# A change to a kernel

A Trainium2 kernel in Tile. Each change is traced through the code before it is run; then its result is given, and at the end why.

## The inputs

From the reference program:

~~~python
D_MODEL = 1024
BATCH = 1
SEQ = 256
DEPTH = 1
PLE_DIM = 256
EPS = 1e-6
ROPE_THETA = 500000.0
RET_THETA = 10000.0
BLOCK_Q = 128
CHUNK = 128
N_BRANCH = 4
LRU_WIDTH = D_MODEL
LRU_BLOCKS = 16
LRU_BLOCK = LRU_WIDTH // LRU_BLOCKS
CONV_WIDTH = 4
LRU_C = 8.0
DIFF_HEADS = 8
DIFF_DH = D_MODEL // (2 * DIFF_HEADS)
DIFF_ROT = DIFF_DH // 4
MLA_HEADS = 8
MLA_NOPE = 128
MLA_ROPE = 64
MLA_V = 128
MLA_Q_LORA = 3 * D_MODEL // 8
MLA_KV_LORA = D_MODEL // 4
RET_HEADS = 8
RET_DK = 64
RET_DV = 128
D_FF = 4 * D_MODEL
IN_SIZES = (LRU_WIDTH, LRU_WIDTH,
            DIFF_HEADS * 2 * DIFF_DH, DIFF_HEADS * 2 * DIFF_DH, DIFF_HEADS * 2 * DIFF_DH,
            MLA_Q_LORA, MLA_KV_LORA, MLA_ROPE,
            RET_HEADS * RET_DK, RET_HEADS * RET_DK, RET_HEADS * RET_DV, RET_HEADS * RET_DV,
            N_BRANCH * D_MODEL)
IN_OFFSETS = tuple(sum(IN_SIZES[:j]) for j in range(1, len(IN_SIZES)))
N_IN = sum(IN_SIZES)
kernel_name = 'hybrid_gated_bidir_encoder'
~~~

The reference program's inputs, by name, type and shape:

~~~text
x: float32 [1, 256, 1024]
p: float32 [1, 1, 256, 256]
norm1_g: float32 [1, 1024]
w_in: float32 [1, 1024, 12992]
gate_b: float32 [1, 4, 1024]
conv_w: float32 [1, 4, 1024]
conv_b: float32 [1, 1024]
lru_wa: float32 [1, 2, 16, 64, 64]
lru_ba: float32 [1, 2, 1024]
lru_wx: float32 [1, 2, 16, 64, 64]
lru_bx: float32 [1, 2, 1024]
lru_lambda: float32 [1, 2, 1024]
diff_q_g: float32 [1, 64]
diff_k_g: float32 [1, 64]
diff_lam: float32 [1, 4, 64]
diff_sub_g: float32 [1, 128]
mla_qa_g: float32 [1, 384]
mla_wuq: float32 [1, 384, 1536]
mla_kva_g: float32 [1, 256]
mla_wukv: float32 [1, 256, 2048]
mla_q_g: float32 [1, 192]
mla_k_g: float32 [1, 192]
ret_gn_g: float32 [1, 128]
w_br_a: float32 [1, 1024, 1024]
w_br_b: float32 [1, 1024, 1024]
w_br_c: float32 [1, 1024, 1024]
w_br_d: float32 [1, 1024, 1024]
w_out: float32 [1, 1024, 1024]
norm2_g: float32 [1, 1024]
w_ff1: float32 [1, 1024, 4096]
w_ff2: float32 [1, 4096, 1024]
norm3_g: float32 [1, 1024]
w_ple_gate: float32 [1, 1024, 1024]
w_ple_proj: float32 [1, 256, 1024]
~~~

## The kernel

This version passes the check below.

~~~python
from contextlib import ExitStack
import concourse.bass as bass
import concourse.tile as tile
from concourse import mybir
from concourse.masks import make_identity
from concourse._compat import with_exitstack
F32 = mybir.dt.float32
F32R = mybir.dt.float32r
AF = mybir.ActivationFunctionType
ALU = mybir.AluOpType
AX = mybir.AxisListType
P = 128
S = 256
D = 1024
EPS = 1e-6
LAM_INIT = 0.8 - 0.6
N4, N2, NR = 13, 9, 5
O_AX, O_AG, O_BQ, O_BK, O_BV = 0, 1024, 2048, 3072, 4096
O_CQ, O_CKV, O_DQ, O_DK, O_DV, O_DG, O_G = 5120, 5504, 5824, 6336, 6848, 7872, 8896
def _plan():
    plan = []
    def A(name, k_rows, n0, nn, r0=0):
        for k0 in range(0, k_rows, 512):
            plan.append((name, r0 + k0, min(512, k_rows - k0), n0, nn, 'a'))
    def B(name, n0, nn):
        for c in range(n0, n0 + nn, 256):
            plan.append((name, 0, 1024, c, 256, 'b'))
    B('w_in', O_AX, 2048)
    for n0, nn in ((O_BQ, 3072), (O_DQ, 3072)):
        for c in range(n0, n0 + nn, 512):
            A('w_in', 1024, c, 512)
    A('w_in', 1024, O_CQ, 384)
    A('w_in', 1024, O_CKV, 320)
    for hp in range(4):
        A('mla_wuq', 384, 384 * hp, 384)
        A('mla_wukv', 256, 512 * hp, 512)
    B('w_in', O_G, 4096)
    for n in 'abcd':
        B('w_br_' + n, 0, 1024)
    for name, k_rows in (('w_out', 1024), ('w_ff2', 4096), ('w_ple_gate', 1024), ('w_ple_proj', 256)):
        for c in (0, 512):
            A(name, k_rows, c, 512)
    B('w_ff1', 0, 4096)
    return plan
def _offsets():
    offs, n = {}, 0
    for e in _plan():
        offs[e[:1] + e[1:2] + e[3:4]] = (n, e)
        n += e[2] * e[4]
    return offs, n
def _pack_weights(w):
    import numpy as np
    offs, n = _offsets()
    flat = np.empty(n, np.float32)
    for o, (name, r0, rows, n0, nn, mode) in offs.values():
        v = w[name][0][r0:r0 + rows, n0:n0 + nn].reshape(rows // P, P, nn)
        if mode == 'a':
            v = v.transpose(1, 0, 2)
        else:
            v = v.reshape(rows // P, P, nn // P, P).transpose(1, 2, 0, 3)
        flat[o:o + rows * nn] = v.reshape(-1)
    return flat
_COLS = (('norm1_g', 8), ('conv_w', 32), ('conv_b', 8), ('lru_ba', 16), ('lru_bx', 16), ('lru_lambda', 16),
         ('mla_qa_g', 3), ('mla_kva_g', 2), ('norm2_g', 8), ('norm3_g', 8), ('gate_b', 32), ('diff_sub_g', 1),
         ('ret_gn_g', 1), ('mla_q_g', 1), ('mla_k_g', 1), ('diff_q_g', 1), ('diff_k_g', 1))
_COL = {}
for _n, _k in _COLS:
    _COL[_n] = sum(_COL_k for _COL_n, _COL_k in _COLS[:len(_COL)])
N_COL = sum(k for _, k in _COLS)
O_GR, O_LAM, O_ROPE = N_COL, N_COL + 320, N_COL + 576
N_PAR = N_COL + 576 + 576
def _pack_params(w):
    import numpy as np
    out = np.empty((P, N_PAR), np.float32)
    for name, k in _COLS:
        v = np.asarray(w[name][0])
        if name in ('diff_q_g', 'diff_k_g'):
            v = np.concatenate([np.ones(16, np.float32), v[16:]] * 2)
        elif name in ('mla_q_g', 'mla_k_g'):
            v = v[:P]
        out[:, _COL[name]:_COL[name] + k] = v.reshape(k, P).T
    rows = []
    for dn, mn in (('diff_q_g', 'mla_q_g'), ('diff_k_g', 'mla_k_g')):
        d, m = np.asarray(w[dn][0])[:16], np.asarray(w[mn][0])[P:]
        rows += [d, m, d[8:], d[:8], m[32:], m[:32]]
    rows.append(np.asarray(w['diff_lam'][0]).reshape(-1))
    out[:, O_GR:O_ROPE] = np.concatenate(rows)[None, :]
    out[:, O_ROPE:] = _rope().reshape(2, P, 288).transpose(1, 0, 2).reshape(P, 576)
    return out
def _pack_lru(w):
    import numpy as np
    out = np.zeros((2, 2, P, 2, 4, P), np.float32)
    for y, name in enumerate(('lru_wa', 'lru_wx')):
        v = np.asarray(w[name][0]).reshape(2, 2, 4, 2, 64, 64)
        for e in range(2):
            out[:, :, 64 * e:64 * e + 64, y, :, 64 * e:64 * e + 64] = v[:, :, :, e].transpose(1, 0, 3, 2, 4)
    return out
def _rope():
    import numpy as np
    def tab(rot, theta):
        inv = np.float32(theta) ** (-np.arange(0, rot, 2, dtype=np.float32) / np.float32(rot))
        ang = np.arange(S, dtype=np.float32)[:, None] * inv.astype(np.float32)[None, :]
        c, s = np.cos(ang).astype(np.float32), np.sin(ang).astype(np.float32)
        return [c, c, -s, s]
    return np.concatenate(tab(16, 500000.0) + tab(64, 500000.0) + tab(64, 10000.0), axis=1).astype(np.float32)
def _decay():
    import numpy as np
    lg = np.log1p(-np.exp2(-5.0 - np.arange(8, dtype=np.float64)))
    i = np.arange(S, dtype=np.float64)
    dist = np.abs(i[:, None] - i[None, :]).reshape(2, P, S).transpose(1, 0, 2)
    return np.ascontiguousarray(np.exp(lg[None, :, None, None] * dist[:, None]).astype(np.float32))
def _pack(w):
    import numpy as np
    return {'x': np.asarray(w['x']), 'weights': _pack_weights(w), 'params': _pack_params(w), 'lru': _pack_lru(w),
            'pT': np.ascontiguousarray(np.asarray(w['p'])[0, 0].T.reshape(2, P, S).transpose(1, 0, 2)),
            'decay': _decay()}
@with_exitstack
def encoder_kernel(ctx: ExitStack, tc: tile.TileContext, a, out, dbg=None):
    nc = tc.nc
    MULT, ADD, SUB, MAX = ALU.mult, ALU.add, ALU.subtract, ALU.max
    const = ctx.enter_context(tc.tile_pool(name="const", bufs=1))
    ring = ctx.enter_context(tc.tile_pool(name="ring", bufs=4))
    psacc = ctx.enter_context(tc.tile_pool(name="psacc", bufs=4, space=bass.MemoryType.PSUM))
    psmm = ctx.enter_context(tc.tile_pool(name="psmm", bufs=4, space=bass.MemoryType.PSUM))
    small = ctx.enter_context(tc.tile_pool(name="small", bufs=4))
    def acc_bank():
        return psacc.tile([P, 512], F32, tag="acc", name="acc")
    def mm_bank():
        return psmm.tile([P, 512], F32, tag="mm", name="mm")
    def tt(o, x, y, op):
        nc.vector.tensor_tensor(out=o, in0=x, in1=y, op=op)
    def stt(o, x, s, y, op0, op1):
        nc.vector.scalar_tensor_tensor(out=o, in0=x, scalar=s, in1=y, op0=op0, op1=op1)
    def act(o, x, f, **kw):
        nc.scalar.activation(o, x, f, **kw)
    def mm(o, lhsT, rhs, start, stop):
        nc.tensor.matmul(o, lhsT=lhsT, rhs=rhs, start=start, stop=stop)
    def transpose(o, x):
        nc.tensor.transpose(o, x, ident[:x.shape[0], :x.shape[0]])
    def split(hi, lo, src):
        act(hi, src, AF.Copy)
        tt(lo, src, hi.bitcast(F32), SUB)
    def split_scaled(hi, lo, src, col):
        act(hi, src, AF.Copy, scale=col)
        stt(lo, src, col, hi.bitcast(F32), MULT, SUB)
    xs = const.tile([P, 2, D], F32, name="xs")
    for t in range(2):
        nc.sync.dma_start(xs[:, t, :], a['x'][0, t * P:(t + 1) * P, :])
    ident = const.tile([P, P], F32, name="ident")
    make_identity(nc, ident)
    eps = const.tile([P, 4], F32, name="eps")
    for j, v in enumerate((EPS, 64 * EPS, 192 * EPS, 1e-33)):
        nc.vector.memset(eps[:, j:j + 1], v)
    par = const.tile([P, N_PAR], F32, name="par")
    nc.sync.dma_start(par, a['params'])
    def c1(name, j=0):
        return par[:, _COL[name] + j:_COL[name] + j + 1]
    gr = par[:, O_GR:O_LAM].rearrange("p (j c w) -> p j c w", j=2, c=2)
    rope = par[:, O_ROPE:].rearrange("p (t w) -> p t w", t=2)
    lv = par[:, O_LAM:O_ROPE].rearrange("p (a b c) -> p a b c", a=2, b=2)
    rg = const.tile([P, 2, 2, 2, 80], F32, name="rg")
    for j in range(2):
        for cs in range(2):
            for o, w, r0 in ((0, 16, 16 * cs), (16, 64, 32 + 64 * cs)):
                g = gr[:, j, cs, o:o + w].unsqueeze(1).to_broadcast([P, 2, w])
                tt(rg[:, j, cs, :, o:o + w], rope[:, :, r0:r0 + w], g, MULT)
    lamp = const.tile([P, 2, 64], F32, name="lamp")
    tt(lamp, lv[:, :, 0, :], lv[:, :, 1, :], MULT)
    lams = const.tile([P, 4], F32, name="lams")
    nc.vector.tensor_reduce(out=lams[:, 0:2], in_=lamp, axis=AX.X, op=ADD)
    act(lams[:, 0:2], lams[:, 0:2], AF.Exp)
    stt(lams[:, 2:3], lams[:, 1:2], -LAM_INIT, lams[:, 0:1], ADD, SUB)
    neglam = lams[:, 2:3]
    subg = const.tile([P, 1], F32, name="subg")
    nc.vector.tensor_scalar(out=subg, in0=c1('diff_sub_g'), scalar1=1.0 - LAM_INIT, scalar2=None, op0=MULT)
    lamc = par[:, _COL['lru_lambda']:_COL['lru_lambda'] + 16]
    sp = const.tile([P, 2, 16], F32, name="sp")
    spt = const.tile([P, 4, 16], F32, name="spt")
    y_, s_, z_, q_ = (spt[:, j, :] for j in range(4))
    act(y_, lamc, AF.Abs)
    act(y_, y_, AF.Exp, scale=-1.0)
    nc.vector.tensor_scalar(out=s_, in0=y_, scalar1=2.0, scalar2=None, op0=ADD)
    nc.vector.reciprocal(s_, s_)
    tt(s_, s_, y_, MULT)
    tt(z_, s_, s_, MULT)
    nc.vector.tensor_scalar(out=q_, in0=z_, scalar1=1.0 / 19, scalar2=None, op0=MULT)
    for n in (17, 15, 13, 11, 9, 7, 5, 3):
        stt(q_, q_, 1.0 / n, z_, ADD, MULT)
    stt(q_, q_, 1.0, s_, ADD, MULT)
    nc.vector.tensor_scalar(out=y_, in0=lamc, scalar1=-1.0, scalar2=0.0, op0=MULT, op1=MAX)
    stt(y_, q_, 2.0, y_, MULT, ADD)
    nc.vector.tensor_scalar(out=sp[:, 0, :], in0=y_, scalar1=8.0, scalar2=None, op0=MULT)
    nc.vector.tensor_scalar(out=sp[:, 1, :], in0=y_, scalar1=-8.0, scalar2=None, op0=MULT)
    nhalf = const.tile([P, 16], F32, name="nhalf")
    nc.vector.memset(nhalf, -0.5)
    def rsqrt(v, scale, bias, e):
        nc.gpsimd.tensor_scalar(out=v, in0=v, scalar1=scale, scalar2=bias, op0=MULT, op1=ADD)
        nc.gpsimd.tensor_tensor(out=v, in0=v, in1=e, op=ALU.pow)
    def e2(n):
        return nhalf[:, :2 * n].rearrange("p (t n) -> p t n", t=2)
    xTh = const.tile([P, 8, S], F32R, name="xTh")
    xTl = const.tile([P, 8, S], F32R, name="xTl")
    def norm_to_T(src, gname, t, scratch):
        st = small.tile([P, 2], F32, tag="nst", name="nst")
        xn = scratch()
        act(xn, src, AF.Square, accum_out=st[:, 0:1])
        act(st[:, 1:2], st[:, 0:1], AF.Sqrt, scale=1.0 / D, bias=eps[:, 0:1])
        nc.vector.reciprocal(st[:, 1:2], st[:, 1:2])
        nc.vector.tensor_scalar(out=xn, in0=src, scalar1=st[:, 1:2], scalar2=None, op0=MULT)
        for k4 in range(2):
            ps = mm_bank()
            for k in range(4):
                transpose(ps[:, k * P:(k + 1) * P], xn[:, (4 * k4 + k) * P:(4 * k4 + k + 1) * P])
            for k in range(4):
                kk = 4 * k4 + k
                split_scaled(xTh[:, kk, t * P:(t + 1) * P], xTl[:, kk, t * P:(t + 1) * P],
                             ps[:, k * P:(k + 1) * P], c1(gname, kk))
    offs, _ = _offsets()
    def load(name, r0, n0):
        o, (_, _, rows, _, nn, mode) = offs[name, r0, n0]
        sz = rows * nn // P
        raw = ring.tile([P, 2048], F32, tag="raw", name="raw", bufs=3)
        nc.sync.dma_start(raw[:, :sz], a['weights'][o:o + rows * nn].rearrange("(p c) -> p c", c=sz))
        return raw
    def pieces(raw, o, n):
        hi = ring.tile([P, 1024], F32R, tag="hi", name="hi", bufs=NR)
        lo = ring.tile([P, 1024], F32R, tag="lo", name="lo", bufs=NR)
        split(hi[:, :n], lo[:, :n], raw[:, o:o + n])
        return hi, lo
    def a_mode(xh, xl, name, KT, n0, nn, toks=(0, 1)):
        ps = [acc_bank()[:, :nn] for _ in toks]
        for k0 in range(0, KT, 4):
            kc = min(4, KT - k0)
            with tc.high_priority():
                raw = load(name, k0 * P, n0)
            for p0 in range(0, kc, 2):
                kp = min(2, kc - p0)
                with tc.high_priority():
                    hi, lo = pieces(raw, p0 * nn, kp * nn)
                for o, t in zip(ps, toks):
                    ck = slice(t * P, (t + 1) * P)
                    for j in range(kp):
                        k = k0 + p0 + j
                        w = slice(j * nn, (j + 1) * nn)
                        mm(o, xh(k)[:, ck], hi[:, w], k == 0, False)
                        mm(o, xh(k)[:, ck], lo[:, w], False, False)
                        mm(o, xl(k)[:, ck], hi[:, w], False, k == KT - 1)
        return ps
    def b_mode(xh, xl, name, n0):
        ps = acc_bank().rearrange("p (f s) -> p f s", s=S)
        with tc.high_priority():
            raw = load(name, 0, n0)
        for f in range(2):
            with tc.high_priority():
                hi, lo = pieces(raw, f * 1024, 1024)
            for k in range(8):
                w = slice(k * P, (k + 1) * P)
                mm(ps[:, f, :], hi[:, w], xh(k), k == 0, False)
                mm(ps[:, f, :], hi[:, w], xl(k), False, False)
                mm(ps[:, f, :], lo[:, w], xh(k), False, k == 7)
        return ps
    W_in = 'w_in'
    xh = lambda k: xTh[:, k, :]
    xl = lambda k: xTl[:, k, :]
    with tc.tile_pool(name="br", bufs=1) as br:
        def tmp4(name, dt=F32):
            return br.tile([P, 1024], dt, tag="tmp4", name=name, bufs=N4)
        def tmp2(name, dt=F32):
            return br.tile([P, 512], dt, tag="tmp2", name=name, bufs=N2)
        for t in range(2):
            norm_to_T(xs[:, t, :], 'norm1_g', t, lambda: tmp4("xn"))
        merged = br.tile([P, 8, S], F32, name="merged")
        def yhl():
            yh = br.tile([P, 8, S], F32R, tag="yh", name="yh", bufs=1)
            yl = br.tile([P, 8, S], F32R, tag="yl", name="yl", bufs=1)
            return yh, yl
        def merge(i, yh, yl, wname):
            for f2 in range(4):
                g = br.tile([P, 2, S], F32, tag="gate", name="gate", bufs=2)
                ps = b_mode(xh, xl, W_in, O_G + i * D + f2 * 256)
                for f in range(2):
                    act(g[:, f, :], ps[:, f, :], AF.Sigmoid, bias=c1('gate_b', i * 8 + f2 * 2 + f))
                ps = b_mode(lambda k: yh[:, k, :], lambda k: yl[:, k, :], wname, f2 * 256)
                m = merged[:, 2 * f2:2 * f2 + 2, :]
                if i == 0:
                    tt(m, ps, g, MULT)
                else:
                    tt(g, ps, g, MULT)
                    tt(m, m, g, ADD)
        def a_in(f4):
            xc = tmp4("xc").rearrange("p (f s) -> p f s", s=S)
            for f2 in range(2):
                ps = b_mode(xh, xl, W_in, O_AX + f4 * 512 + f2 * 256)
                for f in range(2):
                    i = 2 * f2 + f
                    j = 4 * f4 + i
                    act(xc[:, i, :], ps[:, f, :], AF.Identity, scale=c1('conv_w', 16 + j), bias=c1('conv_b', j))
                    for w, o0, i0, n in ((0, 2, 0, 254), (1, 1, 0, 255), (3, 0, 1, 255)):
                        stt(xc[:, i, o0:o0 + n], ps[:, f, i0:i0 + n], c1('conv_w', 8 * w + j),
                            xc[:, i, o0:o0 + n], MULT, ADD)
            bds = []
            for d in range(2):
                b = tmp4("bd")
                nc.sync.dma_start(b, a['lru'][f4, d].rearrange("p y f n -> p (y f n)"))
                b = b.rearrange("p (y f n) -> p y f n", y=2, n=P)
                bds.append(b)
            return xc, bds
        def a_mix(f4, xc, bds, yh, yl):
            h0 = None
            for d in range(2):
                rr = tmp4("rr").rearrange("p (f s) -> p f s", s=S)
                ii = tmp4("ii").rearrange("p (f s) -> p f s", s=S)
                aa = tmp4("aa").rearrange("p (f s) -> p f s", s=S)
                for f2 in range(2):
                    for y, (dst, bn) in enumerate(((rr, 'lru_ba'), (ii, 'lru_bx'))):
                        ps = mm_bank().rearrange("p (f s) -> p f s", s=S)
                        for f in range(2):
                            mm(ps[:, f, :], bds[d][:, y, 2 * f2 + f, :], xc[:, 2 * f2 + f, :], True, True)
                        for f in range(2):
                            act(dst[:, 2 * f2 + f, :], ps[:, f, :], AF.Sigmoid,
                                bias=c1(bn, 8 * d + 4 * f4 + 2 * f2 + f))
                for j in range(4):
                    c = 8 * d + 4 * f4 + j
                    act(aa[:, j, :], rr[:, j, :], AF.Exp, scale=sp[:, 1, c:c + 1])
                    act(rr[:, j, :], rr[:, j, :], AF.Tanh, scale=sp[:, 0, c:c + 1])
                for f2 in range(2):
                    v = slice(2 * f2, 2 * f2 + 2)
                    sq = tmp2("sq").rearrange("p (f s) -> p f s", s=S)
                    act(sq, aa[:, v, :], AF.Square)
                    stt(rr[:, v, :], sq, 1.0, rr[:, v, :], ADD, MULT)
                tt(ii, ii, xc, MULT)
                act(rr, rr, AF.Sqrt, bias=eps[:, 3:4])
                tt(ii, ii, rr, MULT)
                first = 0 if d == 0 else S - 1
                nc.vector.memset(aa[:, :, first:first + 1], 0.0)
                ao, uo, ho = (x.rearrange("p f s -> p (f s)") for x in (aa, ii, rr))
                if d == 1:
                    ao, uo, ho = ao[:, ::-1], uo[:, ::-1], ho[:, ::-1]
                nc.vector.tensor_tensor_scan(out=ho, data0=ao, data1=uo, initial=0.0, op0=MULT, op1=ADD)
                if d == 0:
                    h0 = rr
            tt(rr, rr, h0, ADD)
            for f2 in range(2):
                ps = b_mode(xh, xl, W_in, O_AG + f4 * 512 + f2 * 256)
                gel = tmp2("gel").rearrange("p (f s) -> p f s", s=S)
                act(gel, ps, AF.Gelu_apprx_tanh)
                v = slice(2 * f2, 2 * f2 + 2)
                w = slice(4 * f4 + 2 * f2, 4 * f4 + 2 * f2 + 2)
                tt(gel, rr[:, v, :], gel, MULT)
                split(yh[:, w, :], yl[:, w, :], gel)
        def rope_rows(dst, src, C, Sn, half, shape):
            ta = tmp2("ropea")
            tb = tmp2("ropeb")
            n = 1
            for s in shape:
                n *= s
            if len(shape) == 3:
                ta, tb = (x[:, :n].rearrange("p (a b c) -> p a b c", a=shape[0], b=shape[1]) for x in (ta, tb))
            else:
                ta, tb = (x[:, :n].rearrange("p (a b) -> p a b", a=shape[0]) for x in (ta, tb))
            tt(ta, src, C, MULT)
            tt(tb[..., 0:half], src[..., half:2 * half], Sn[..., 0:half], MULT)
            tt(tb[..., half:2 * half], src[..., 0:half], Sn[..., half:2 * half], MULT)
            tt(dst, ta, tb, ADD)
        def pair_T(src):
            pt = mm_bank().rearrange("p (h s) -> p h s", s=S)
            for h in range(2):
                for t in range(2):
                    transpose(pt[:, h, t * P:(t + 1) * P], src(t, h))
            return pt
        def y_to_T(y, c, yh, yl, gcol):
            for h2 in range(2):
                pt = pair_T(lambda t, h: y[:, t, 2 * h2 + h, :])
                w = slice(4 * c + 2 * h2, 4 * c + 2 * h2 + 2)
                split_scaled(yh[:, w, :], yl[:, w, :], pt, gcol)
        def b_in(c):
            qT = tmp4("bqT").rearrange("p (h s) -> p h s", s=S)
            kT = tmp4("bkT").rearrange("p (h s) -> p h s", s=S)
            v = tmp4("bv").rearrange("p (t h e) -> p t h e", t=2, e=P)
            rq = None
            for j, (o0, dst) in enumerate(((O_BQ, qT), (O_BK, kT))):
                ps = a_mode(xh, xl, W_in, 8, o0 + 512 * c, 512)
                ss = small.tile([P, 2, 8], F32, tag=f"brs{j}", name="brs", bufs=2)
                xr = tmp4("bx").rearrange("p (t g e) -> p t g e", t=2, e=64)
                for t in range(2):
                    sq = tmp2("bsq")
                    act(sq, ps[t], AF.Square)
                    nc.vector.tensor_reduce(out=ss[:, t, :], in_=sq.rearrange("p (g e) -> p g e", e=64),
                                            axis=AX.X, op=ADD)
                    if j == 0:
                        act(xr[:, t], ps[t].rearrange("p (g e) -> p g e", e=64), AF.Copy)
                if j == 0:
                    rq = ss
                    rsqrt(ss, 1.0, 64 * EPS, e2(8))
                else:
                    rsqrt(ss, 1.0 / 64, EPS, e2(8))
                if j == 1:
                    for t in range(2):
                        tt(xr[:, t], ps[t].rearrange("p (g e) -> p g e", e=64),
                           ss[:, t, :].unsqueeze(2).to_broadcast([P, 8, 64]), MULT)
                xv = xr[:, :, :, 0:16]
                C = rg[:, j, 0, :, 0:16].unsqueeze(2).to_broadcast([P, 2, 8, 16])
                Sn = rg[:, j, 1, :, 0:16].unsqueeze(2).to_broadcast([P, 2, 8, 16])
                rope_rows(xv, xv, C, Sn, 8, (2, 8, 16))
                for h2 in range(2):
                    pt = pair_T(lambda t, h: xr[:, t, 4 * h2 + 2 * h:4 * h2 + 2 * h + 2, :]
                                .rearrange("p g e -> p (g e)"))
                    act(dst[:, 2 * h2:2 * h2 + 2, :], pt, AF.Copy, scale=c1(('diff_q_g', 'diff_k_g')[j]))
            ps = a_mode(xh, xl, W_in, 8, O_BV + 512 * c, 512)
            for t in range(2):
                act(v[:, t], ps[t].rearrange("p (h e) -> p h e", e=P), AF.Copy)
            return qT, kT, v, rq
        def b_mix(c, qT, kT, v, rq, yh, yl):
            y = tmp4("by").rearrange("p (t h e) -> p t h e", t=2, e=P)
            ss = small.tile([P, 2, 4], F32, tag="bss", name="bss", bufs=2)
            r1 = small.tile([P, 2, 4], F32, tag="br1", name="br1", bufs=2)
            for h in range(4):
                e = tmp4("be").rearrange("p (m t s) -> p m t s", t=2, m=2)
                sm = small.tile([P, 2, 2, 2], F32, tag="bsm", name="bsm")
                pm = [mm_bank().rearrange("p (t s) -> p t s", s=S) for _ in range(2)]
                for t in range(2):
                    for m in range(2):
                        w = slice(64 * m, 64 * m + 64)
                        mm(pm[m][:, t, :], qT[w, h, t * P:(t + 1) * P], kT[w, h, :], True, True)
                for m in range(2):
                    nc.vector.tensor_reduce(out=sm[:, 0, m, :], in_=pm[m], axis=AX.X, op=MAX, negate=True)
                    tt(sm[:, 0, m, :], sm[:, 0, m, :], rq[:, :, 2 * h + m], MULT)
                    for t in range(2):
                        act(e[:, m, t, :], pm[m][:, t, :], AF.Exp, scale=rq[:, t, 2 * h + m:2 * h + m + 1],
                            bias=sm[:, 0, m, t:t + 1], accum_out=sm[:, 1, m, t:t + 1])
                rs = small.tile([P, 2, 2], F32, tag="brs", name="brs")
                nc.vector.reciprocal(rs, sm[:, 1])
                nc.vector.tensor_copy(r1[:, :, h], rs[:, 0, :])
                stt(rs[:, 1, :], rs[:, 1, :], neglam, sm[:, 1, 0, :], MULT, MULT)
                for t in range(2):
                    stt(e[:, 0, t, :], e[:, 1, t, :], rs[:, 1, t:t + 1], e[:, 0, t, :], MULT, ADD)
                pt = pair_T(lambda t, k: e[:, 0, t, k * P:(k + 1) * P])
                aT = tmp2("baT").rearrange("p (k s) -> p k s", s=S)
                act(aT, pt, AF.Copy)
                po = mm_bank()[:, 0:256].rearrange("p (t e) -> p t e", e=P)
                for t in range(2):
                    for k in range(2):
                        mm(po[:, t, :], aT[:, k, t * P:(t + 1) * P], v[:, k, h, :], k == 0, k == 1)
                act(y[:, :, h, :], po, AF.Copy)
                sq = tmp2("bosq")[:, 0:256].rearrange("p (t e) -> p t e", e=P)
                act(sq, po, AF.Square)
                nc.vector.tensor_reduce(out=ss[:, :, h], in_=sq, axis=AX.X, op=ADD)
            tt(ss, ss, r1, MULT)
            tt(ss, ss, r1, MULT)
            rsqrt(ss, 1.0 / P, EPS, e2(4))
            tt(ss, ss, r1, MULT)
            tt(y, y, ss.unsqueeze(3).to_broadcast([P, 2, 4, P]), MULT)
            y_to_T(y, c, yh, yl, subg)
        def c_in():
            cs = [tmp4("cs") for _ in range(2)]
            sc = small.tile([P, 2, 4], F32, tag="csc", name="csc", bufs=1)
            for c0, n0, w, nn, j in ((0, O_CQ, 384, 384, 0), (384, O_CKV, 256, 320, 1)):
                ps = a_mode(xh, xl, W_in, 8, n0, nn)
                for t in range(2):
                    sq = tmp2("csq")
                    act(sq[:, :w], ps[t][:, :w], AF.Square, accum_out=sc[:, t, j:j + 1])
                    if j == 1:
                        act(sq[:, w:nn], ps[t][:, w:nn], AF.Square, accum_out=sc[:, t, 2:3])
                        act(cs[t][:, 640:704], ps[t][:, w:nn], AF.Copy)
                rsqrt(sc[:, :, j:j + 1], 1.0 / w, EPS, e2(1))
                for t in range(2):
                    nc.vector.tensor_scalar(out=cs[t][:, c0:c0 + w], in0=ps[t][:, :w], scalar1=sc[:, t, j:j + 1],
                                            scalar2=None, op0=MULT)
            cTh = br.tile([P, 5, S], F32R, name="cTh")
            cTl = br.tile([P, 5, S], F32R, name="cTl")
            for k in range(5):
                pt = mm_bank()[:, :S]
                for t in range(2):
                    transpose(pt[:, t * P:(t + 1) * P], cs[t][:, k * P:(k + 1) * P])
                g = c1('mla_qa_g', k) if k < 3 else c1('mla_kva_g', k - 3)
                split_scaled(cTh[:, k, :], cTl[:, k, :], pt, g)
            kpr = small.tile([P, 2, 64], F32, tag="kpr", name="kpr", bufs=1)
            for t in range(2):
                x = cs[t][:, 640:704]
                C, Sn = rg[:, 1, 0, t, 16:80], rg[:, 1, 1, t, 16:80]
                ta = tmp2("kpa")
                tt(ta[:, 0:64], x, C, MULT)
                tt(ta[:, 64:96], x[:, 32:64], Sn[:, 0:32], MULT)
                tt(ta[:, 96:128], x[:, 0:32], Sn[:, 32:64], MULT)
                tt(kpr[:, t, :], ta[:, 0:64], ta[:, 64:128], ADD)
            return cTh, cTl, sc, kpr
        def c_proj(hp, cTh, cTl, sc, kpr):
            qn = tmp2("cqn").rearrange("p (h s) -> p h s", s=S)
            kn = tmp2("ckn").rearrange("p (h s) -> p h s", s=S)
            pe = tmp2("cpe").rearrange("p (j s) -> p j s", s=S)
            v = tmp2("cv").rearrange("p (t h e) -> p t h e", t=2, e=P)
            rq = small.tile([P, 2, 2], F32, tag="crq", name="crq", bufs=4)
            rk = small.tile([P, 2, 2], F32, tag="crk", name="crk", bufs=2)
            ps = a_mode(lambda k: cTh[:, k, :], lambda k: cTl[:, k, :], 'mla_wuq', 3, 384 * hp, 384)
            qs = tmp4("cqs")[:, :768].rearrange("p (t h e) -> p t h e", t=2, h=2)
            for t in range(2):
                pv = ps[t].rearrange("p (h e) -> p h e", h=2)
                act(qs[:, t], pv, AF.Copy)
                sq = tmp2("cqsq")[:, :384].rearrange("p (h e) -> p h e", h=2)
                act(sq, pv, AF.Square)
                nc.vector.tensor_reduce(out=rq[:, t, :], in_=sq, axis=AX.X, op=ADD)
            rsqrt(rq, 1.0, 192 * EPS, e2(2))
            pp = tmp2("cpp").rearrange("p (j t h e) -> p j t h e", j=2, t=2, h=2)
            C = rg[:, 0, 0, :, 16:80].unsqueeze(2).to_broadcast([P, 2, 2, 64])
            Sn = rg[:, 0, 1, :, 16:80].unsqueeze(2).to_broadcast([P, 2, 2, 64])
            rope_rows(pp[:, 0], qs[:, :, :, 128:192], C, Sn, 32, (2, 2, 64))
            act(qn, pair_T(lambda t, h: qs[:, t, h, 0:128]), AF.Copy, scale=c1('mla_q_g'))
            ps = a_mode(lambda k: cTh[:, 3 + k, :], lambda k: cTl[:, 3 + k, :], 'mla_wukv', 2, 512 * hp, 512)
            pv = [x.rearrange("p (h c e) -> p h c e", h=2, c=2) for x in ps]
            for t in range(2):
                act(v[:, t], pv[t][:, :, 1, :], AF.Copy)
                sq = tmp2("cksq")[:, :256].rearrange("p (h e) -> p h e", h=2)
                act(sq, pv[t][:, :, 0, :], AF.Square)
                nc.vector.tensor_reduce(out=rk[:, t, :], in_=sq, axis=AX.X, op=ADD)
            tt(rk, rk, sc[:, :, 2:3].to_broadcast([P, 2, 2]), ADD)
            rsqrt(rk, 1.0 / 192, EPS, e2(2))
            ks = tmp2("cks").rearrange("p (t h e) -> p t h e", t=2, h=2)
            for t in range(2):
                tt(ks[:, t], pv[t][:, :, 0, :], rk[:, t, :].unsqueeze(2).to_broadcast([P, 2, P]), MULT)
                tt(pp[:, 1, t], kpr[:, t].unsqueeze(1).to_broadcast([P, 2, 64]),
                   rk[:, t, :].unsqueeze(2).to_broadcast([P, 2, 64]), MULT)
            act(kn, pair_T(lambda t, h: ks[:, t, h, :]), AF.Copy, scale=c1('mla_k_g'))
            act(pe, pair_T(lambda t, j: pp[:, j, t].rearrange("p h e -> p (h e)")), AF.Copy)
            return qn, kn, pe, v, rq
        def c_mix(hp, qn, kn, pe, v, rq, yh, yl):
            po = mm_bank().rearrange("p (h s) -> p h s", s=S)
            for h in range(2):
                w = slice(64 * h, 64 * h + 64)
                e = tmp2("ce").rearrange("p (t s) -> p t s", s=S)
                sm = small.tile([P, 2, 2], F32, tag="csm", name="csm")
                ps = mm_bank().rearrange("p (t s) -> p t s", s=S)
                for t in range(2):
                    ck = slice(t * P, (t + 1) * P)
                    mm(ps[:, t, :], qn[:, h, ck], kn[:, h, :], True, False)
                    mm(ps[:, t, :], pe[w, 0, ck], pe[w, 1, :], False, True)
                nc.vector.tensor_reduce(out=sm[:, :, 0], in_=ps, axis=AX.X, op=MAX, negate=True)
                tt(sm[:, :, 0], sm[:, :, 0], rq[:, :, h], MULT)
                for t in range(2):
                    act(e[:, t, :], ps[:, t, :], AF.Exp, scale=rq[:, t, h:h + 1], bias=sm[:, t, 0:1],
                        accum_out=sm[:, t, 1:2])
                nc.vector.reciprocal(sm[:, :, 1], sm[:, :, 1])
                for t in range(2):
                    nc.vector.tensor_scalar(out=e[:, t, :], in0=e[:, t, :], scalar1=sm[:, t, 1:2], scalar2=None,
                                            op0=MULT)
                eT = tmp2("ceT").rearrange("p (k s) -> p k s", s=S)
                act(eT, pair_T(lambda t, k: e[:, t, k * P:(k + 1) * P]), AF.Copy)
                for k in range(2):
                    mm(po[:, h, :], v[:, k, h, :], eT[:, k, :], k == 0, k == 1)
            split(yh[:, 2 * hp:2 * hp + 2, :], yl[:, 2 * hp:2 * hp + 2, :], po)
        def d_in():
            qk = []
            for j, o0 in enumerate((O_DQ, O_DK)):
                ps = a_mode(xh, xl, W_in, 8, o0, 512)
                xr = tmp4("dx").rearrange("p (t h e) -> p t h e", t=2, e=64)
                for t in range(2):
                    C = rope[:, t, 160:224].unsqueeze(1).to_broadcast([P, 8, 64])
                    Sn = rope[:, t, 224:288].unsqueeze(1).to_broadcast([P, 8, 64])
                    rope_rows(xr[:, t], ps[t].rearrange("p (h e) -> p h e", e=64), C, Sn, 32, (8, 64))
                dst = tmp4("dqk").rearrange("p (h s) -> p h s", s=S)
                for h4 in range(2):
                    pt = pair_T(lambda t, h: xr[:, t, 4 * h4 + 2 * h:4 * h4 + 2 * h + 2, :]
                                .rearrange("p g e -> p (g e)"))
                    act(dst[:, 2 * h4:2 * h4 + 2, :], pt, AF.Copy, scale=1.0 if j == 0 else 0.125)
                qk.append(dst)
            return qk
        def d_vg(c):
            v = tmp4("dv").rearrange("p (t h e) -> p t h e", t=2, e=P)
            sg = tmp4("dsg").rearrange("p (t h e) -> p t h e", t=2, e=P)
            dec = []
            for j in range(2):
                d = tmp4("dec").rearrange("p (h k s) -> p h k s", h=2, s=S)
                nc.sync.dma_start(d, a['decay'][:, 4 * c + 2 * j:4 * c + 2 * j + 2])
                dec.append(d)
            ps = a_mode(xh, xl, W_in, 8, O_DV + 512 * c, 512)
            for t in range(2):
                act(v[:, t], ps[t].rearrange("p (h e) -> p h e", e=P), AF.Copy)
            ps = a_mode(xh, xl, W_in, 8, O_DG + 512 * c, 512)
            for t in range(2):
                pv = ps[t].rearrange("p (h e) -> p h e", e=P)
                act(sg[:, t], pv, AF.Sigmoid)
                tt(sg[:, t], sg[:, t], pv, MULT)
            return v, sg, dec
        def d_mix(c, q, k_, v, sg, dec, yh, yl):
            y = tmp4("dy").rearrange("p (t h e) -> p t h e", t=2, e=P)
            mv = small.tile([P, 2, 4, 2], F32, tag="dmv", name="dmv", bufs=2)
            for h in range(4):
                w = slice(64 * (h % 2), 64 * (h % 2) + 64)
                g = 2 * c + h // 2
                ps = mm_bank().rearrange("p (k s) -> p k s", s=S)
                for k in range(2):
                    mm(ps[:, k, :], k_[w, g, k * P:(k + 1) * P], q[w, g, :], True, True)
                st = tmp2("dst").rearrange("p (k s) -> p k s", s=S)
                tt(st, ps, dec[h // 2][:, h % 2], MULT)
                po = mm_bank()[:, 0:256].rearrange("p (t e) -> p t e", e=P)
                for t in range(2):
                    for k in range(2):
                        mm(po[:, t, :], st[:, k, t * P:(t + 1) * P], v[:, k, h, :], k == 0, k == 1)
                act(y[:, :, h, :], po, AF.Copy)
                bn = small.tile([P, 2, 6], F32, tag="dbn", name="dbn")
                for t in range(2):
                    nc.vector.bn_stats(bn[:, t, :], y[:, t, h, :])
                    nc.vector.bn_aggr(mv[:, t, h, :], bn[:, t, :])
            rsqrt(mv[:, :, :, 1], 1.0, EPS, e2(4))
            for t in range(2):
                for h in range(4):
                    nc.vector.tensor_scalar(out=y[:, t, h, :], in0=y[:, t, h, :], scalar1=mv[:, t, h, 0:1],
                                            scalar2=mv[:, t, h, 1:2], op0=SUB, op1=MULT)
            tt(y, y, sg, MULT)
            y_to_T(y, c, yh, yl, c1('ret_gn_g'))
        def dump(n, yh, yl):
            if dbg is not None:
                dbg(nc, n, yh, yl)
        ai = [a_in(0), a_in(1)]
        yy = yhl()
        bi = [b_in(0)]
        a_mix(0, *ai[0], *yy)
        bi.append(b_in(1))
        a_mix(1, *ai[1], *yy)
        dump('a', *yy)
        merge(0, *yy, 'w_br_a')
        yy = yhl()
        ci = c_in()
        b_mix(0, *bi[0], *yy)
        cp = [c_proj(0, *ci)]
        b_mix(1, *bi[1], *yy)
        dump('b', *yy)
        merge(1, *yy, 'w_br_b')
        yy = yhl()
        for hp in range(1, 4):
            cp.append(c_proj(hp, *ci))
            c_mix(hp - 1, *cp[hp - 1], *yy)
        q, k_ = d_in()
        c_mix(3, *cp[3], *yy)
        dump('c', *yy)
        merge(2, *yy, 'w_br_c')
        yy = yhl()
        vg = [d_vg(0)]
        vg.append(d_vg(1))
        d_mix(0, q, k_, *vg[0], *yy)
        d_mix(1, q, k_, *vg[1], *yy)
        dump('d', *yy)
        merge(3, *yy, 'w_br_d')
        mTh, mTl = yhl()
        for f2 in range(4):
            w = slice(2 * f2, 2 * f2 + 2)
            split(mTh[:, w, :], mTl[:, w, :], merged[:, w, :])
        dump('m', mTh, mTl)
        for c in range(2):
            ps = a_mode(lambda k: mTh[:, k, :], lambda k: mTl[:, k, :], 'w_out', 8, 512 * c, 512)
            for t in range(2):
                o = xs[:, t, 512 * c:512 * c + 512]
                tt(o, ps[t], o, ADD)
    with tc.tile_pool(name="ff", bufs=1) as ff:
        pt = ff.tile([P, 2, S], F32, name="pt")
        nc.sync.dma_start(pt, a['pT'])
        pTh = ff.tile([P, 2, S], F32R, name="pTh")
        pTl = ff.tile([P, 2, S], F32R, name="pTl")
        split(pTh, pTl, pt)
        proj = ff.tile([P, 2, D], F32, name="proj")
        for c in range(2):
            ps = a_mode(lambda k: pTh[:, k, :], lambda k: pTl[:, k, :], 'w_ple_proj', 2, 512 * c, 512)
            for t in range(2):
                act(proj[:, t, 512 * c:512 * c + 512], ps[t], AF.Copy)
        for t in range(2):
            norm_to_T(xs[:, t, :], 'norm2_g', t, lambda: ff.tile([P, D], F32, tag="xn", name="xn", bufs=2))
        hTh = ff.tile([P, 32, S], F32R, name="hTh")
        hTl = ff.tile([P, 32, S], F32R, name="hTl")
        for f2 in range(16):
            ps = b_mode(xh, xl, 'w_ff1', f2 * 256)
            rl = ff.tile([P, 2, S], F32, tag="rl", name="rl", bufs=3)
            act(rl, ps, AF.Relu)
            tt(rl, rl, rl, MULT)
            split(hTh[:, 2 * f2:2 * f2 + 2, :], hTl[:, 2 * f2:2 * f2 + 2, :], rl)
        for c in range(2):
            ps = a_mode(lambda k: hTh[:, k, :], lambda k: hTl[:, k, :], 'w_ff2', 32, 512 * c, 512)
            for t in range(2):
                o = xs[:, t, 512 * c:512 * c + 512]
                tt(o, ps[t], o, ADD)
        for t in range(2):
            norm_to_T(xs[:, t, :], 'norm3_g', t, lambda: ff.tile([P, D], F32, tag="xn", name="xn", bufs=2))
        for c in range(2):
            ps = a_mode(xh, xl, 'w_ple_gate', 8, 512 * c, 512)
            for t in range(2):
                g = ff.tile([P, 512], F32, tag="pg", name="pg", bufs=4)
                cc = slice(512 * c, 512 * c + 512)
                act(g, ps[t], AF.Sigmoid)
                tt(g, g, proj[:, t, cc], MULT)
                tt(g, g, xs[:, t, cc], ADD)
                nc.sync.dma_start(out[0, t * P:(t + 1) * P, cc], g)
def kernel(**inputs):
    import numpy as _np
    import concourse.bacc as _bacc
    import concourse.tile as _tile
    from concourse import mybir as _mybir
    from concourse.bass_utils import run_bass_kernel_spmd as _run
    nc = _bacc.Bacc("TRN2", target_bir_lowering=False, num_devices=1)
    arrays, args = {}, {}
    for name, v in _pack({n: _np.asarray(v) for n, v in inputs.items()}).items():
        arrays[f"in_{name}_dram"] = v
        args[name] = nc.dram_tensor(f"in_{name}_dram", v.shape, _mybir.dt.from_np(v.dtype), kind="ExternalInput").ap()
    out = nc.dram_tensor("out_0_dram", (1, S, D), F32, kind="ExternalOutput").ap()
    with _tile.TileContext(nc) as tc:
        encoder_kernel(tc, args, out)
    r = _run(nc, [arrays], core_ids=[0])
    return r.results[0]["out_0_dram"]
~~~

## The check

Each version is built for the chip and then run in the instruction-level simulator with its race detector on. The run must end, and the outputs must be finite and agree with the reference within bounds. A version can fail by a data race, a semaphore race, a deadlock, NaN or inf, wrong values, a read of memory that it has not written, or a refusal by the build. The simulator fills memory that was never written with NaN and refuses most reads of bytes that still belong to an earlier tile. Tile gives a tile its slot at its first write; tiles of one tag take their slots in the order in which the code first writes them, while other ready work may be reordered; a deadlock over slots is found when the kernel is built.

## Change 1, to the kernel above

~~~diff
--- before.py
+++ after.py
@@ -14,7 +14,7 @@
 D = 1024
 EPS = 1e-6
 LAM_INIT = 0.8 - 0.6
-N4, N2, NR = 13, 9, 5
+N4, N2, NR, NY, NG = 12, 10, 5, 8, 4
 O_AX, O_AG, O_BQ, O_BK, O_BV = 0, 1024, 2048, 3072, 4096
 O_CQ, O_CKV, O_DQ, O_DK, O_DV, O_DG, O_G = 5120, 5504, 5824, 6336, 6848, 7872, 8896
 def _plan():
@@ -115,7 +115,7 @@
             'pT': np.ascontiguousarray(np.asarray(w['p'])[0, 0].T.reshape(2, P, S).transpose(1, 0, 2)),
             'decay': _decay()}
 @with_exitstack
-def encoder_kernel(ctx: ExitStack, tc: tile.TileContext, a, out, dbg=None):
+def encoder_kernel(ctx: ExitStack, tc: tile.TileContext, a, out):
     nc = tc.nc
     MULT, ADD, SUB, MAX = ALU.mult, ALU.add, ALU.subtract, ALU.max
     const = ctx.enter_context(tc.tile_pool(name="const", bufs=1))
@@ -143,9 +143,12 @@
     def split_scaled(hi, lo, src, col):
         act(hi, src, AF.Copy, scale=col)
         stt(lo, src, col, hi.bitcast(F32), MULT, SUB)
-    xs = const.tile([P, 2, D], F32, name="xs")
-    for t in range(2):
-        nc.sync.dma_start(xs[:, t, :], a['x'][0, t * P:(t + 1) * P, :])
+    keep = const.tile([P, 2048], F32, name="keep")
+    merged = keep.rearrange("p (k s) -> p k s", s=S)
+    xs = keep.rearrange("p (t d) -> p t d", t=2)
+    def load_x(t, pool_tile):
+        nc.sync.dma_start(pool_tile, a['x'][0, t * P:(t + 1) * P, :])
+        return pool_tile
     ident = const.tile([P, P], F32, name="ident")
     make_identity(nc, ident)
     eps = const.tile([P, 4], F32, name="eps")
@@ -267,20 +270,28 @@
             return br.tile([P, 1024], dt, tag="tmp4", name=name, bufs=N4)
         def tmp2(name, dt=F32):
             return br.tile([P, 512], dt, tag="tmp2", name=name, bufs=N2)
+        with tc.high_priority():
+            x0 = [load_x(t, tmp4("x0")) for t in range(2)]
         for t in range(2):
-            norm_to_T(xs[:, t, :], 'norm1_g', t, lambda: tmp4("xn"))
-        merged = br.tile([P, 8, S], F32, name="merged")
+            norm_to_T(x0[t], 'norm1_g', t, lambda: tmp4("xn"))
         def yhl():
-            yh = br.tile([P, 8, S], F32R, tag="yh", name="yh", bufs=1)
-            yl = br.tile([P, 8, S], F32R, tag="yl", name="yl", bufs=1)
-            return yh, yl
-        def merge(i, yh, yl, wname):
+            return [[br.tile([P, 4, S], F32R, tag="y4", name="y4", bufs=NY) for _ in range(2)] for _ in range(2)]
+        def yk(y, i):
+            return lambda k: y[k // 4][i][:, k % 4, :]
+        def yw(y, k, n=2):
+            return y[k // 4][0][:, k % 4:k % 4 + n, :], y[k // 4][1][:, k % 4:k % 4 + n, :]
+        def gates(i):
+            gs = []
             for f2 in range(4):
-                g = br.tile([P, 2, S], F32, tag="gate", name="gate", bufs=2)
+                g = br.tile([P, 2, S], F32, tag="gate", name="gate", bufs=NG)
                 ps = b_mode(xh, xl, W_in, O_G + i * D + f2 * 256)
                 for f in range(2):
                     act(g[:, f, :], ps[:, f, :], AF.Sigmoid, bias=c1('gate_b', i * 8 + f2 * 2 + f))
-                ps = b_mode(lambda k: yh[:, k, :], lambda k: yl[:, k, :], wname, f2 * 256)
+                gs.append(g)
+            return gs
+        def merge(i, gs, y, wname):
+            for f2, g in enumerate(gs):
+                ps = b_mode(yk(y, 0), yk(y, 1), wname, f2 * 256)
                 m = merged[:, 2 * f2:2 * f2 + 2, :]
                 if i == 0:
                     tt(m, ps, g, MULT)
@@ -305,7 +316,7 @@
                 b = b.rearrange("p (y f n) -> p y f n", y=2, n=P)
                 bds.append(b)
             return xc, bds
-        def a_mix(f4, xc, bds, yh, yl):
+        def a_mix(f4, xc, bds):
             h0 = None
             for d in range(2):
                 rr = tmp4("rr").rearrange("p (f s) -> p f s", s=S)
@@ -340,14 +351,15 @@
                 if d == 0:
                     h0 = rr
             tt(rr, rr, h0, ADD)
+            return rr
+        def a_out(f4, rr, yy):
             for f2 in range(2):
                 ps = b_mode(xh, xl, W_in, O_AG + f4 * 512 + f2 * 256)
                 gel = tmp2("gel").rearrange("p (f s) -> p f s", s=S)
                 act(gel, ps, AF.Gelu_apprx_tanh)
                 v = slice(2 * f2, 2 * f2 + 2)
-                w = slice(4 * f4 + 2 * f2, 4 * f4 + 2 * f2 + 2)
                 tt(gel, rr[:, v, :], gel, MULT)
-                split(yh[:, w, :], yl[:, w, :], gel)
+                split(*yw(yy, 4 * f4 + 2 * f2), gel)
         def rope_rows(dst, src, C, Sn, half, shape):
             ta = tmp2("ropea")
             tb = tmp2("ropeb")
@@ -368,11 +380,10 @@
                 for t in range(2):
                     transpose(pt[:, h, t * P:(t + 1) * P], src(t, h))
             return pt
-        def y_to_T(y, c, yh, yl, gcol):
+        def y_to_T(y, c, yy, gcol):
             for h2 in range(2):
                 pt = pair_T(lambda t, h: y[:, t, 2 * h2 + h, :])
-                w = slice(4 * c + 2 * h2, 4 * c + 2 * h2 + 2)
-                split_scaled(yh[:, w, :], yl[:, w, :], pt, gcol)
+                split_scaled(*yw(yy, 4 * c + 2 * h2), pt, gcol)
         def b_in(c):
             qT = tmp4("bqT").rearrange("p (h s) -> p h s", s=S)
             kT = tmp4("bkT").rearrange("p (h s) -> p h s", s=S)
@@ -410,7 +421,7 @@
             for t in range(2):
                 act(v[:, t], ps[t].rearrange("p (h e) -> p h e", e=P), AF.Copy)
             return qT, kT, v, rq
-        def b_mix(c, qT, kT, v, rq, yh, yl):
+        def b_mix(c, qT, kT, v, rq, yy):
             y = tmp4("by").rearrange("p (t h e) -> p t h e", t=2, e=P)
             ss = small.tile([P, 2, 4], F32, tag="bss", name="bss", bufs=2)
             r1 = small.tile([P, 2, 4], F32, tag="br1", name="br1", bufs=2)
@@ -450,7 +461,7 @@
             rsqrt(ss, 1.0 / P, EPS, e2(4))
             tt(ss, ss, r1, MULT)
             tt(y, y, ss.unsqueeze(3).to_broadcast([P, 2, 4, P]), MULT)
-            y_to_T(y, c, yh, yl, subg)
+            y_to_T(y, c, yy, subg)
         def c_in():
             cs = [tmp4("cs") for _ in range(2)]
             sc = small.tile([P, 2, 4], F32, tag="csc", name="csc", bufs=1)
@@ -466,14 +477,15 @@
                 for t in range(2):
                     nc.vector.tensor_scalar(out=cs[t][:, c0:c0 + w], in0=ps[t][:, :w], scalar1=sc[:, t, j:j + 1],
                                             scalar2=None, op0=MULT)
-            cTh = br.tile([P, 5, S], F32R, name="cTh")
-            cTl = br.tile([P, 5, S], F32R, name="cTl")
+            cq = [tmp4("cqT", F32R).rearrange("p (k s) -> p k s", s=S) for _ in range(2)]
+            ckv = [tmp2("ckvT", F32R).rearrange("p (k s) -> p k s", s=S) for _ in range(2)]
             for k in range(5):
                 pt = mm_bank()[:, :S]
                 for t in range(2):
                     transpose(pt[:, t * P:(t + 1) * P], cs[t][:, k * P:(k + 1) * P])
                 g = c1('mla_qa_g', k) if k < 3 else c1('mla_kva_g', k - 3)
-                split_scaled(cTh[:, k, :], cTl[:, k, :], pt, g)
+                hl = [x[:, k, :] for x in cq] if k < 3 else [x[:, k - 3, :] for x in ckv]
+                split_scaled(*hl, pt, g)
             kpr = small.tile([P, 2, 64], F32, tag="kpr", name="kpr", bufs=1)
             for t in range(2):
                 x = cs[t][:, 640:704]
@@ -483,15 +495,15 @@
                 tt(ta[:, 64:96], x[:, 32:64], Sn[:, 0:32], MULT)
                 tt(ta[:, 96:128], x[:, 0:32], Sn[:, 32:64], MULT)
                 tt(kpr[:, t, :], ta[:, 0:64], ta[:, 64:128], ADD)
-            return cTh, cTl, sc, kpr
-        def c_proj(hp, cTh, cTl, sc, kpr):
+            return cq, ckv, sc, kpr
+        def c_proj(hp, cq, ckv, sc, kpr):
             qn = tmp2("cqn").rearrange("p (h s) -> p h s", s=S)
             kn = tmp2("ckn").rearrange("p (h s) -> p h s", s=S)
             pe = tmp2("cpe").rearrange("p (j s) -> p j s", s=S)
             v = tmp2("cv").rearrange("p (t h e) -> p t h e", t=2, e=P)
             rq = small.tile([P, 2, 2], F32, tag="crq", name="crq", bufs=4)
             rk = small.tile([P, 2, 2], F32, tag="crk", name="crk", bufs=2)
-            ps = a_mode(lambda k: cTh[:, k, :], lambda k: cTl[:, k, :], 'mla_wuq', 3, 384 * hp, 384)
+            ps = a_mode(lambda k: cq[0][:, k, :], lambda k: cq[1][:, k, :], 'mla_wuq', 3, 384 * hp, 384)
             qs = tmp4("cqs")[:, :768].rearrange("p (t h e) -> p t h e", t=2, h=2)
             for t in range(2):
                 pv = ps[t].rearrange("p (h e) -> p h e", h=2)
@@ -505,7 +517,7 @@
             Sn = rg[:, 0, 1, :, 16:80].unsqueeze(2).to_broadcast([P, 2, 2, 64])
             rope_rows(pp[:, 0], qs[:, :, :, 128:192], C, Sn, 32, (2, 2, 64))
             act(qn, pair_T(lambda t, h: qs[:, t, h, 0:128]), AF.Copy, scale=c1('mla_q_g'))
-            ps = a_mode(lambda k: cTh[:, 3 + k, :], lambda k: cTl[:, 3 + k, :], 'mla_wukv', 2, 512 * hp, 512)
+            ps = a_mode(lambda k: ckv[0][:, k, :], lambda k: ckv[1][:, k, :], 'mla_wukv', 2, 512 * hp, 512)
             pv = [x.rearrange("p (h c e) -> p h c e", h=2, c=2) for x in ps]
             for t in range(2):
                 act(v[:, t], pv[t][:, :, 1, :], AF.Copy)
@@ -522,7 +534,7 @@
             act(kn, pair_T(lambda t, h: ks[:, t, h, :]), AF.Copy, scale=c1('mla_k_g'))
             act(pe, pair_T(lambda t, j: pp[:, j, t].rearrange("p h e -> p (h e)")), AF.Copy)
             return qn, kn, pe, v, rq
-        def c_mix(hp, qn, kn, pe, v, rq, yh, yl):
+        def c_mix(hp, qn, kn, pe, v, rq, yy):
             po = mm_bank().rearrange("p (h s) -> p h s", s=S)
             for h in range(2):
                 w = slice(64 * h, 64 * h + 64)
@@ -546,7 +558,7 @@
                 act(eT, pair_T(lambda t, k: e[:, t, k * P:(k + 1) * P]), AF.Copy)
                 for k in range(2):
                     mm(po[:, h, :], v[:, k, h, :], eT[:, k, :], k == 0, k == 1)
-            split(yh[:, 2 * hp:2 * hp + 2, :], yl[:, 2 * hp:2 * hp + 2, :], po)
+            split(*yw(yy, 2 * hp), po)
         def d_in():
             qk = []
             for j, o0 in enumerate((O_DQ, O_DK)):
@@ -580,7 +592,7 @@
                 act(sg[:, t], pv, AF.Sigmoid)
                 tt(sg[:, t], sg[:, t], pv, MULT)
             return v, sg, dec
-        def d_mix(c, q, k_, v, sg, dec, yh, yl):
+        def d_mix(c, q, k_, v, sg, dec, yy):
             y = tmp4("dy").rearrange("p (t h e) -> p t h e", t=2, e=P)
             mv = small.tile([P, 2, 4, 2], F32, tag="dmv", name="dmv", bufs=2)
             for h in range(4):
@@ -606,50 +618,40 @@
                     nc.vector.tensor_scalar(out=y[:, t, h, :], in0=y[:, t, h, :], scalar1=mv[:, t, h, 0:1],
                                             scalar2=mv[:, t, h, 1:2], op0=SUB, op1=MULT)
             tt(y, y, sg, MULT)
-            y_to_T(y, c, yh, yl, c1('ret_gn_g'))
-        def dump(n, yh, yl):
-            if dbg is not None:
-                dbg(nc, n, yh, yl)
+            y_to_T(y, c, yy, c1('ret_gn_g'))
         ai = [a_in(0), a_in(1)]
-        yy = yhl()
+        ya = yhl()
         bi = [b_in(0)]
-        a_mix(0, *ai[0], *yy)
+        ha = [a_mix(0, *ai[0])]
+        yb = yhl()
         bi.append(b_in(1))
-        a_mix(1, *ai[1], *yy)
-        dump('a', *yy)
-        merge(0, *yy, 'w_br_a')
-        yy = yhl()
+        ha.append(a_mix(1, *ai[1]))
+        b_mix(0, *bi[0], yb)
+        for f4 in range(2):
+            a_out(f4, ha[f4], ya)
         ci = c_in()
-        b_mix(0, *bi[0], *yy)
-        cp = [c_proj(0, *ci)]
-        b_mix(1, *bi[1], *yy)
-        dump('b', *yy)
-        merge(1, *yy, 'w_br_b')
-        yy = yhl()
-        for hp in range(1, 4):
-            cp.append(c_proj(hp, *ci))
-            c_mix(hp - 1, *cp[hp - 1], *yy)
+        b_mix(1, *bi[1], yb)
+        merge(0, gates(0), ya, 'w_br_a')
+        yc = yhl()
+        for hp in range(4):
+            c_mix(hp, *c_proj(hp, *ci), yc)
         q, k_ = d_in()
-        c_mix(3, *cp[3], *yy)
-        dump('c', *yy)
-        merge(2, *yy, 'w_br_c')
-        yy = yhl()
-        vg = [d_vg(0)]
-        vg.append(d_vg(1))
-        d_mix(0, q, k_, *vg[0], *yy)
-        d_mix(1, q, k_, *vg[1], *yy)
-        dump('d', *yy)
-        merge(3, *yy, 'w_br_d')
-        mTh, mTl = yhl()
+        merge(1, gates(1), yb, 'w_br_b')
+        yd = yhl()
+        for c in range(2):
+            vg = d_vg(c)
+            d_mix(c, q, k_, *vg, yd)
+        merge(2, gates(2), yc, 'w_br_c')
+        merge(3, gates(3), yd, 'w_br_d')
+        ym = yhl()
         for f2 in range(4):
-            w = slice(2 * f2, 2 * f2 + 2)
-            split(mTh[:, w, :], mTl[:, w, :], merged[:, w, :])
-        dump('m', mTh, mTl)
+            split(*yw(ym, 2 * f2), merged[:, 2 * f2:2 * f2 + 2, :])
+        x0 = [load_x(t, tmp4("x0")) for t in range(2)]
         for c in range(2):
-            ps = a_mode(lambda k: mTh[:, k, :], lambda k: mTl[:, k, :], 'w_out', 8, 512 * c, 512)
-            for t in range(2):
-                o = xs[:, t, 512 * c:512 * c + 512]
-                tt(o, ps[t], o, ADD)
+            ps = a_mode(yk(ym, 0), yk(ym, 1), 'w_out', 8, 512 * c, 512)
+            for t in range(2):
+                w = slice(512 * c, 512 * c + 512)
+                tt(xs[:, t, w], ps[t], x0[t][:, w], ADD)
     with tc.tile_pool(name="ff", bufs=1) as ff:
         pt = ff.tile([P, 2, S], F32, name="pt")
         nc.sync.dma_start(pt, a['pT'])
~~~

### Trace

1. Diff in order.
- Constants: `N4` 13→12, `N2` 9→10, new `NY`=8, `NG`=4. `dbg` is dropped.
- `xs` becomes a view of `keep` [P,2048], which `merged` also views; `load_x` is a DMA into a given tile.
- Start of `br`: two tmp4 tiles `x0` feed `norm_to_T`.
- `yhl` returns four tag-`y4` tiles, with helpers `yk` and `yw`. `gates` is split from `merge`, tag `gate`, four buffers.
- `a_mix` returns `rr`; `a_out` writes y.
- `cTh`/`cTl` become two tmp4 (`cq`) and two tmp2 (`ckv`) tiles.
- The main order changes, and the residual adds a reloaded `x0` into `xs`.

2. Space, since the pool is nearly full. Old `br`: tmp4 13·4096=53248, tmp2 9·2048=18432, `merged` 8192, `yh`+`yl` 16384, `gate` 4096, `cTh`+`cTl` 10240; sum 110592. New: 12·4096=49152, 10·2048=20480, y4 8·4096=32768, gate 4·2048=8192; sum 110592. In `const`, `keep` takes 8192 bytes and old `xs` took 8192. `ring`, `small` and `ff` keep their tags. The total is the same to the byte.

3. Do `merged` and `xs` clash in `keep`? `merge(0…)` writes `merged` first by `tt(m, ps, g, MULT)` for f2=0..3, columns 0..2047, so every byte is written before `tt(m, m, g, ADD)`. The four `split(*yw(ym, 2 * f2), merged[...])` calls read everything. Only afterwards does `tt(xs[:, t, w], ps[t], x0[t][:, w], ADD)` write; at c=0,t=0 that is bytes 0..2047, formerly k=0,1. Both are views of one tile, so Tile orders the write behind the reads, and `ps` itself needs `ym`. c=0,1 with t=0,1 cover all of `xs` before `norm2_g` reads it. Nothing reads `xs` earlier, because norm1 now takes `x0[t]`.

4. Is the tmp4 count enough with one slot fewer? Slots are taken at first write in code order. A tile counts while a later line still accesses it.
- Norm: two `x0` and at most two `xn`, 4.
- `a_in(0)`, `a_in(1)`: xc and two bd each, 6. All x0 and xn are dead.
- `b_in(0)`: bx 7, qT 8, bx dies, bx 8, kT 9, bx dies, v 9.
- `a_mix(0)` d=0: rr 10, ii 11; the bd of d=0 is last read by the f2=1 matmuls, ahead of the first `aa` write; aa then makes 11. After d=0: 9 live (xc, one bd, ai1 3, bi0 3, h0). d=1: rr 10, ii 11, bd dies, aa 11. At the end: ai1 3, bi0 3, rr 1 = 7.
- `b_in(1)`: peak 10, ends at 10.

5. `a_mix(1)` is the tight place: 10 live plus rr, ii, aa looks like 13 against 12. Does it stall? The line `mm(ps[:, f, :], bds[d][:, y, 2 * f2 + f, :], ...)` runs for both f2 and both y before `act(aa[:, j, :], rr[:, j, :], AF.Exp, ...)`. So rr 11, ii 12, `bds[0]` released 11, aa 12. After d=0: ii and aa die, leaving xc, bd1, h0, bi 6, ha0 = 10. d=1: rr 11, ii 12, `bds[1]` released, aa 12. It fits with none spare. After the closing `tt(rr, rr, h0, ADD)`: bi 6, ha 2 = 8.

6. The rest of tmp4. `b_mix(0)`: be 9, by 10, be of the next head reuses; peak 10; leaves 5. `a_out` frees both ha: 3. `c_in`: cs 5, cqT 7, then 5 once cs is read into kpr. `b_mix(1)`: 7, leaving 2. `c_proj` adds qs: 3. `d_in`: at most two dx/dqk above. `d_vg`: q, k_, two dec, v, sg = 6, dy 7; the second trip is the same. Final x0: 2.

7. Can early allocation by ready later work break the count? The earliest unfinished instruction in code order finds only code-earlier tiles of its tag holding slots, since first writes keep code order. The ones without later accessors finish and free. In straight code like this kernel's, counts that fit in code order for every tag therefore cannot cycle, high-priority loads included.

8. tmp2, 10 slots. Worst in `c_proj`: ckv 2, pp, qn, v, ks, kn, pe = 8. While ropea and ropeb live: ckv 2, pp, those 2 = 5. `c_mix`: ckv 2, qn, kn, pe, v, ce, ceT = 8. Before `c_in` everything is transient. It fits.

9. y4, 8 slots, by first writes: yb[0] pair in `b_mix(0)` (2), ya four in `a_out` (6), yb[1] pair in `b_mix(1)` (8). `merge(0)` releases ya: 4. yc in four `c_mix` calls: 8. `merge(1, …, yb)` comes before `d_mix`, so yd brings it to 8 again. `merge(2)` and `merge(3)` precede ym: 4. No overrun.

10. gate, 4 slots: `gates(i)` is evaluated before `merge` and fills four; `merge` consumes all before the next `gates`. Their acc banks free after each Sigmoid, as each `b_mode` holds one of four.

11. Indices. `yw(yy, 4*f4+2*f2)` gives y[f4], columns 2·f2..+2; f4=1,f2=1 is k=6 → y[1], 2:4. `c_mix` hp=3 is k=6 likewise. `yk(y,0)(7)` is y[1][0][:,3,:]. Hi and lo are positions 0 and 1 in both helpers. Each tile gets both halves written before its merge. In `c_in`, k=0..2 writes `cq` blocks 0..2 of four, and k=3,4 writes `ckv` 0,1; `c_proj` reads with KT=3 and KT=2, so the unwritten fourth `cq` block is never read.

12. Legality. The new F32R tiles receive ScalarE Copy and VectorE subtract in SBUF, then feed TensorE as the moving or stationary operand. VectorE takes one PSUM input at the residual, `ps[t]`; the Trainium skill's PSUM page allows one such input. `x0` is loaded by DMA from DRAM to SBUF, no PSUM involved.

13. Moved lifetimes in `small`: brs0 has two buffers, and both bi rq live until their `b_mix`: 2. csc and kpr have one tile each, made once. crq needs only one at a time now. PSUM mm: `c_mix` holds po (first written after the h=0 transpose) with ps or with the transpose bank, at most 2 of 4.

14. Values: the b branch is computed earlier but merged after `merge(0)`, so i==0 still initialises. The residual uses the same x rows `t*P`. The sums keep their order.

15. Forecast: no fault was met. The riskiest new access is the first write of `aa` in `a_mix(1)`, needing a twelfth tmp4 slot; it closes by the last `bds[d]` matmul preceding it. The version should pass.

Verdict before the run: it passes the check (chance of passing: 90 in 100).

### Result

The version passed the check.

## Why change 1 passed

A near version deadlocked:

~~~text
DeadlockException: Deadlock detected!
Tile cqsq_2758 (needed by I-2759, InstActivation from kernel.py::135) is waiting for a slot of tag 'tmp2' of pool 'br' (bufs=10); all of that tag's slots are held by ckn_2505, ckn_2613, ckvT_1799, ckvT_1800, cpe_2506, cpe_2614, cqn_2504, cqn_2612, cv_2507, cv_2615.
Tile acc_2834 (needed by I-2842, InstMatmult from kernel.py::137) is waiting for a slot of tag 'acc' (without tag= or offset=, a tile's tag is its name) of pool 'psacc' (bufs=4); all of that tag's slots are held by acc_2726, acc_2727, acc_2780, acc_2781.
[cut]
~~~

From that version to this one:

~~~diff
--- before.py
+++ after.py
@@ -634,7 +634,6 @@
         merge(0, gates(0), ya, 'w_br_a')
         yc = yhl()
-        cp = [c_proj(hp, *ci) for hp in range(4)]
         for hp in range(4):
-            c_mix(hp, *cp[hp], yc)
+            c_mix(hp, *c_proj(hp, *ci), yc)
         q, k_ = d_in()
         merge(1, gates(1), yb, 'w_br_b')
~~~

One place that breaks easily is the `tmp2` tag, with `N2` = 10, and the near version's run shows it. Each `c_proj` returns four `tmp2` tiles (`qn`, `kn`, `pe`, `v`) that live until its `c_mix`, and the two `ckvT` tiles live until the last projection. The near version's `cp = [c_proj(hp, *ci) for hp in range(4)]` keeps every projection alive: after two, 2 + 4 + 4 = 10. The message lists exactly those ten holders, and the third projection's `cqsq` waits. Their `c_mix` readers come later in the code, behind the projections. The second line of the message likely follows: four `acc` banks are held, likely the third projection's two `a_mode` results whose `tmp2` readers cannot get slots.

`c_mix(hp, *c_proj(hp, *ci), yc)` keeps one projection at a time. By hand count that is 6 live in `c_proj` and 7 in `c_mix`. The rule, from the task text and the message: a slot stays held until its tile's last access, and first writes within a tag keep code order. By hand count `tmp4` is tighter still: in `a_mix(1)` it reaches 12 of 12, held there by the last `bds[d]` matmul preceding the first write of `aa`.

On a chip. No chip run of this version is shown, and a pass in the simulator leaves that open.

The trace in hindsight. The forecast was right. Step 8 decided the place the near run exposes, though it never quoted the call that interleaves projection and mix; step 5 decided `tmp4`. Step 8 is false in "pp, qn, v, ks, kn, pe = 8": the transposes read `ks` before `kn` is written and `pp` before `pe`, so the peak is 6. It is also false in "ce, ceT = 8": `ce` is transposed before `ceT` is written, giving 7. Both errors are on the safe side. Step 6 is false in "at most two dx/dqk": q, the second `dx` and the second `dqk` make 3. Step 6 is false as well in "be 9, by 10": `be` is transposed before `by` is first written, so `by` is the 9th and the next head's `be` the 10th; the peak of 10 stands. Step 7 rests on general reasoning about the scheduler; the pass settles that this build found no deadlock. Step 2's 110592 bytes recount correctly on both sides.

To carry over. When a change reorders producer and consumer calls over one pool tag, count the tiles each producer returns times the calls made before the first consumer, add the longer-lived tiles and the most temporaries of that tag (here `cqsq`, `ce`) live beside them, and compare with `bufs`.
